# A change to a kernel

A Trainium2 kernel in raw Bass. Each change is traced through the code before it is run; then its result is given, and at the end why.

## The inputs

From the reference program:

~~~python
D_MODEL = 1024
BATCH = 1
SEQ = 512
DEPTH = 1
N_META = 16
GRID_W = 64
Q_BLOCK = 128
HEAD_DIM = 64
ROPE_THETA = 10000.0
EPS = 1e-6
A_HEADS = 8
A_KV_HEADS = 2
A_GROUP = A_HEADS // A_KV_HEADS
A_WIDTH = A_HEADS * HEAD_DIM
A_KV_WIDTH = A_KV_HEADS * HEAD_DIM
B_HEADS = 4
B_VDIM = 2 * HEAD_DIM
B_WIDTH = B_HEADS * B_VDIM
MIX_WIDTH = A_WIDTH + B_WIDTH
IN_WIDTH = A_WIDTH + 2 * A_KV_WIDTH + 3 * B_WIDTH
D_FF = -(-8 * D_MODEL // (3 * 256)) * 256
MLA_HEADS = 8
MLA_Q_RANK = 384
MLA_KV_RANK = 256
MLA_NOPE_DIM = 64
MLA_ROPE_DIM = 32
MLA_V_DIM = 64
MLA_QK_DIM = MLA_NOPE_DIM + MLA_ROPE_DIM
FOX_HEADS = 8
FOX_HEAD_DIM = 64
FOX_WIDTH = FOX_HEADS * FOX_HEAD_DIM
MIX_WIDTH_2 = MLA_HEADS * MLA_V_DIM + FOX_WIDTH
BLOCK_Q = 128
IN_SPLITS = (MLA_Q_RANK, MLA_KV_RANK, MLA_ROPE_DIM, FOX_WIDTH, FOX_WIDTH, FOX_WIDTH, FOX_HEADS)
IN_WIDTH_2 = sum(IN_SPLITS)
PEER_HEADS = 8
N_KEYS = 128
N_EXPERTS = N_KEYS * N_KEYS
PEER_QDIM = 256
PEER_HALF = PEER_QDIM // 2
def setup_inputs(seed=0):
    out = dict(first_inputs(seed))
    for name, value in second_inputs(seed + 1).items():
        if name != "x":
            out[name + "_2"] = value
    return out
def setup_inputs(seed=0):
    import zlib
    import numpy as np
    out = dict(_drawn_inputs(seed))
    spreads = {}
    factors = {'a_q_norm_g': 8.0,
     'a_k_norm_g': 8.0,
     'b_lambda_k1': 8.0,
     'b_lambda_q2': 8.0,
     'b_ada_2': 7.54,
     'norm1_g_2': 8.0,
     'mla_qa_g_2': 8.0,
     'mla_kva_g_2': 8.0,
     'w_uq_2': 2.899,
     'mla_q_g_2': 8.0,
     'mla_k_g_2': 8.0,
     'fox_q_g_2': 8.0,
     'fox_k_g_2': 8.0,
     'norm2_g_2': 8.0}
    for name, (base, spread) in spreads.items():
        noise = np.random.default_rng([zlib.crc32(name.encode()), seed]).standard_normal(out[name].shape)
        drawn = base * np.exp(spread * noise) if base else spread * noise
        out[name] = __import__('jax').numpy.asarray(drawn.astype(out[name].dtype))
    for name, factor in factors.items():
        out[name] = (out[name] * factor).astype(out[name].dtype)
    return out
~~~

## The kernel

This version passes the check below. Parts that the changes do not touch are left out, as marked.

~~~python
from contextlib import ExitStack
import numpy as np
import concourse.bass as bass
from concourse import mybir
ALU = mybir.AluOpType
ACT = mybir.ActivationFunctionType
F32 = mybir.dt.float32
F32R = mybir.dt.float32r
I32 = mybir.dt.int32
U32 = mybir.dt.uint32
AX = mybir.AxisListType
P = 128
D = 1024
KD = D // P
# ... lines 15 to 21 left out
HD = 64
# ... lines 23 to 29 left out
PH, TOPK, NKEYS = 8, 16, 128
SLOTS = PH * TOPK
DT = T - 1
DN = DT * P
NE = NKEYS
# ... lines 35 to 37 left out
CHUNK = 8
NCH = P // CHUNK
# ... lines 40 to 64 left out
def build(nc, wst, wada, x_in, meta_in, cols_in, rowsa_in, rowsb_in, rope_in, const_in, pos_in,
          subk_in, peer_u, peer_v, out):
    ctx = ExitStack()
    with ctx:
        def sb(name, shape, dt=F32):
            return ctx.enter_context(nc.sbuf_tensor(name, shape, dt))
        def sem(name):
            return ctx.enter_context(nc.semaphore(name))
        def cut(arena, at, *dims):
            n = int(np.prod(dims))
            v = arena[:, at:at + n]
            if len(dims) == 2:
                return v.rearrange("p (a b) -> p a b", a=dims[0])
            if len(dims) == 3:
                return v.rearrange("p (a b c) -> p a b c", a=dims[0], b=dims[1])
            return v
        def over(ap, n):
            return ap.unsqueeze(len(ap.shape)).broadcast_to([*ap.shape, n])
        def each(ap, n):
            return ap.unsqueeze(1).broadcast_to([ap.shape[0], n, *ap.shape[1:]])
        ps = ctx.enter_context(nc.psum_tensor("ps", [P, 8, 512], F32))
        x = sb("x", [P, T, D])
        big_at = -(-nc.sbuf_base // 32) * 32
        big = sb("big", [P, WR * CH + 4224])
# ... lines 89 to 91 left out
        r1 = sb("r1", [P, 11360])
# ... lines 93 to 112 left out
        qz = cut(r1, 0, 16, 512)
        kTa = cut(r1, 8192, 2, KEYS)
        kTb = cut(r1, 8192 + 2 * KEYS, 4, KEYS)
# ... lines 116 to 136 left out
        aT = cut(r1, 0, NF, 512)
        sg = cut(r2, 7168, 2, 512)
        xn1 = cut(r1, 4096, 2, D)
# ... lines 140 to 162 left out
        kT_mla = cut(r1, 0, 8, 512)
        kT_fox = cut(r1, 4096, 8, 512)
        v_fox = cut(r1, 8192, T, 512)
# ... lines 166 to 169 left out
        qktok = [[cut(r2, at, 8, MLA_QK), cut(r2, at + 768, 8, MLA_QK)] for at in (12960, 14496)]
# ... lines 171 to 181 left out
        trig = cut(r1, 10240, 5, T * 16)
        fst = cut(r1, 10560, 3, 16, 4)
        mst = cut(r1, 10752, 3, T, 16)
        logf = cut(r1, 10944, 3, 32)
        fcum = cut(r1, 11040, 2, T, 8)
        lst = cut(r1, 11104, 3, 8)
        sst2 = sst
        qpT = cut(r1, 0, 4, 512)
        subk = cut(r1, 2048, 16, P)
        sc = cut(r2, 0, T * 2048)
        scf = cut(r2, 0, T, 2048)
        h2 = cut(r2, 8192, D)
        xn4 = cut(r2, 14336, 2, D)
        gtmp = cut(r1, 10240, 2, 256)
        keys = cut(r1, 10720, NKEYS)
        r1_at = big_at + 4 * (WR * CH + 4224 + 17312)
        hd_hi = cut(halves("hd_hi", r1_at + 4 * 4096, KD * DN), 0, KD, DN)
        hd_lo = cut(halves("hd_lo", r1_at + 4 * (4096 + KD * DN), KD * DN), 0, KD, DN)
        uraw = cut(r2, 9216, UR, D)
        uT_hi = cut(halves("uT_hi", r2_at + 4 * (9216 + UR * D), D), 0, 2, KD // 2, P)
        uT_lo = cut(halves("uT_lo", r2_at + 4 * (10240 + UR * D), D), 0, 2, KD // 2, P)
        x_flat = x.rearrange("p t d -> p (t d)")
        act_ring = ([x_flat[:, DN * s:DN * s + DN] for s in range(INX)]
                    + [r2[:, DN * (AHEAD - 1 - s):DN * (AHEAD - s)] for s in range(INX, AHEAD)])
        topv = cut(r2, 14336, 2, TOPK)
        spare = cut(r2, 14368, 2, P)
        cand = cut(r2, 14624, 2, NCAND)
        bestv = cut(r2, 14896, TOPK)
        topi = cut(r2, 14912, T, 2 * SLOTS).bitcast(U32)
        besti = cut(r2, 15936, T, SLOTS).bitcast(U32)
# ... lines 212 to 219 stand in the diff
        rank_bits = cut(r2, 14368, 2, SLOTS).bitcast(U32)
        ranks = cut(r2, 14624, 2, SLOTS)
        wrap = cut(big, NKEYS * P, SLOTS)
        topf = cut(r1, 11104, 2, SLOTS)
        picks = [v.rearrange("p (a s) -> p a s", a=2) for v in (gates[:, 0, 768:1024], r1[:, 10848:11104], rowsb[:, 0:256])]
        gring = cut(big, 0, 2, DT, GB * P)
        w_of = cut(big, 4096, 2, DN)
        ew_lo = cut(halves("ew_lo", big_at + 4 * 4096, 2 * DN), 0, 2, DN)
        ew_hi = cut(halves("ew_hi", big_at + 4 * (4096 + 2 * DN), 2 * DN), 0, 2, DN)
        v_hi = cut(halves("v_hi", big_at + 4 * 5632, 2 * D), 0, 2, D)
        vraw = cut(r1, 0, VR, D)
        v_lo = cut(halves("v_lo", r1_at, VR * D), 0, VR, D)
        urows = [cut(big, 8192 + D * i, D) for i in range(RW)]
        vrows = [cut(big, 8192 + D * (RW + i), D) for i in range(RW)]
        yacc = cut(big, 8192 + 2 * RW * D, 2, D)
        hot3 = cut(r1, 3072, TOPK, 16)
        ranks3 = cut(r1, 3328, 2, TOPK)
        bits3 = cut(r1, 3360, 2, TOPK).bitcast(U32)
        topf3 = cut(r1, 3392, 2, TOPK)
        wrap3 = cut(r1, 3424, TOPK)
        e3 = cut(r1, 3440, 2, TOPK)
        expf = cut(r1, 3472, TOPK)
        idx = cut(r1, 3488, SLOTS).bitcast(U32)
        dots = cut(r1, 3616, SLOTS)
        wts = cut(r1, 3744, SLOTS)
        u_by_key, v_by_key = (w.rearrange("(a b) d -> a b d", b=NKEYS) for w in (peer_u, peer_v))
        xd = nc.dram_tensor("xd", (T, P, D), F32).ap()
        gd = nc.dram_tensor("gd", (DT, P, NKEYS * P), F32).ap()
# ... lines 248 to 259 left out
        once_act, once_dve = sem("once_act"), sem("once_dve")
        LAM_EXP, C_EXP, LOG, SINES = 1, 2, 3, 4
        LAM_SUMS, LOGITS, LOG_GATES, ANGLES, GATE_SUMS = 1, 2, 3, 4, 5
        sub_sq, sub_rms, mix_ready = sem("sub_sq"), sem("sub_rms"), sem("mix_ready")
        mixt_tr, mixt_ev = sem("mixt_tr"), sem("mixt_ev")
        out_acc, out_add = sem("out_acc"), sem("out_add")
        gu_acc, silu_done, act_ready = sem("gu_acc"), sem("silu_done"), sem("act_ready")
        w_hi_done, w_lo_done = sem("w_hi_done"), sem("w_lo_done")
        mixt_lo = sem("mixt_lo")
        a_hi_done, a_lo_done = sem("a_hi_done"), sem("a_lo_done")
        down_acc, down_add = sem("down_acc"), sem("down_add")
        ada_load = [sem(f"ada_load{i}") for i in range(4)]
        ada_used, gbc_ready, gate_acc, gate_ev = (
            sem(n) for n in ("ada_used", "gbc_ready", "gate_acc", "gate_ev"))
        p2_acc, p2_ev = sem("p2_acc"), sem("p2_ev")
        fx_red, fx_rms, fx_tok, fx_tr, fx_ev = (sem(n) for n in ("fx_red", "fx_rms", "fx_tok", "fx_tr", "fx_ev"))
        fc_acc = sem("fc_acc")
        la_rms, la_n, la_tr, la_T, la_acc, la_ev = (
            sem(n) for n in ("la_rms", "la_n", "la_tr", "la_T", "la_acc", "la_ev"))
        mq_red, mq_rms, mq_tok, mq_tr, mq_ev = (sem(n) for n in ("mq_red", "mq_rms", "mq_tok", "mq_tr", "mq_ev"))
        s2_ready, max2, exp2, pt2, pt2_done, av2, o2_done = (
            sem(n) for n in ("s2_ready", "max2", "exp2", "pt2", "pt2_done", "av2", "o2_done"))
        h2_tr, h2_ev, qp_acc, qp_ev, sk_acc, sk_ev = (
# ... lines 283 to 289 stand in the diff
        v_load = [sem(f"v_load{i}") for i in range(VR)]
        keys_acc, u_tr, u_hi_done, u_lo_done, v_hi_done, v_lo_done = (
            sem(n) for n in ("keys_acc", "u_tr", "u_hi_done", "u_lo_done", "v_hi_done", "v_lo_done"))
        a_acc, a_ready, w_done, ew_hi_done, ew_lo_done, v_acc = (
            sem(n) for n in ("a_acc", "a_ready", "w_done", "ew_hi_done", "ew_lo_done", "v_acc"))
        u_in = [sem(f"u_in{i}") for i in range(RW)]
        v_in = [sem(f"v_in{i}") for i in range(RW)]
        top3, gate3, idx_ready, dots_done, gelu_done, u_row, v_row = (
            sem(n) for n in ("top3", "gate3", "idx_ready", "dots_done", "gelu_done", "u_row", "v_row"))
        y_ready, y_out, x_out, x_back = sem("y_ready"), sem("y_out"), sem("x_out"), sem("x_back")
        ranks_ready, hot_ready = sem("ranks_ready"), sem("hot_ready")
        pj_jobs = [(n, t) for n in range(9) for t in range(T + (n in (2, 5, 6, 7, 8)))]
        QK = sum(n < 7 for n, _ in pj_jobs)
        ln_base = [0, 5, 9, 13]
        def chunk(eng, c):
            eng.wait_ge(w_load[c % WR], 16 * (c // WR + 1))
        def high_of(c):
            if c < W_GU:
                return (mid_hi if c < W_OUT + 2 else w2_hi)[:, (c - W_OUT) % 2, :]
            if c < W_LAT:
                return (w_hi if c < W_IN2 else w2_hi)[:, (c - W_GU) % 2, :]
            return (w2_hi if c < W_O2 + 2 else o2_hi)[:, (c - W_O2) % 2, :]
# ... lines 312 to 337 left out
        dots_step = [row_step(rows3.index((0, 16 * h + 15))) for h in range(PH)]
        head_step = [max(3 * h, row_step(rows3.index((0, 16 * h))) - 10) for h in range(PH)]
        def tops_at(i):
            return [(h, part) for h in range(PH) for part in range(3) if i == head_step[h] + part]
        def stage_free(eng, t):
            if t:
                for q in range(4):
                    eng.wait_ge(g_out[q], 16 * t)
        def each_pick(a):
            return topf[:, a, :].rearrange("p (h r) -> p h r", h=PH).unsqueeze(2).broadcast_to([P, PH, TOPK, TOPK])
        block = ctx.enter_context(nc.Block())
        @block.sync
        def _(sp):
            for t in range(T):
                sp.dma_start(x[:, t, :], x_in[t]).then_inc(x_in_s[t], 16)
            for c in range(WR):
                sp.dma_start(ring[:, c, :], wst[c]).then_inc(w_load[c], 16)
            whole = (NCHUNK - WR) // WR
            with sp.Fori(0, whole) as i:
                for c in range(WR):
                    sp.wait_ge(w_used, i * WR + (c + 1))
                    sp.dma_start(ring[:, c, :], wst[bass.ds(i * WR + (WR + c), 1), :, :].rearrange("a p n -> p (a n)")
                                 ).then_inc(w_load[c], 16)
            for c in range(WR * (whole + 1), NCHUNK):
                sp.wait_ge(w_used, c - WR + 1)
                sp.dma_start(ring[:, c % WR, :], wst[c]).then_inc(w_load[c % WR], 16)
            def load_u(j):
                if j >= UR:
                    sp.wait_ge(u_tr, 2 * (j - UR) + 2)
                sp.dma_start(uraw[:, j % UR, :], u_by_key[:, j, :]).then_inc(u_load[j % UR], 16)
            def load_v(i):
# ... lines 369 to 379 stand in the diff
                if b >= 2:
                    sp.wait_ge(w_done, GB * (b - 1))
                sp.dma_start(gring[:, b % 2],
                             gd[:, :, GB * P * b:GB * P * b + GB * P].rearrange("t p n -> p t n")).then_inc(g_in[b % 2], 16)
            sp.wait_ge(mixt_tr, 2 * T)
            for j in range(UR):
                load_u(j)
            sp.wait_ge(out_add, 8 * T)
            for t in range(T):
# ... lines 389 to 401 stand in the diff
            for j in range(BEFORE[2] + UR, AHEAD + 1):
                load_u(j)
            for b in range(2):
                load_gates(b)
            for j in range(AHEAD + 1, AHEAD + UR):
                load_u(j)
            for i in range(NE):
                if i + AHEAD + UR < NE:
                    load_u(i + AHEAD + UR)
                if i + VR < NE:
                    load_v(i + VR)
                if i % GB == GB - 1 and i // GB + 2 < NE // GB:
                    load_gates(i // GB + 2)
                if i == LAST_ROW + 4:
                    sp.wait_ge(u_row, SLOTS)
                    sp.wait_ge(v_row, SLOTS)
                    sp.wait_ge(x_out, 16 * T)
                    for t in range(T):
                        sp.dma_start(xback[t], xd[t]).then_inc(x_back, 16)
            sp.wait_ge(y_ready, 1)
            sp.dma_start(out[DT], xback[DT]).then_inc(y_out, 16)
            for t in range(DT):
                sp.wait_ge(y_ready, t + 2)
                sp.dma_start(out[t], xback[t]).then_inc(y_out, 16)
            sp.wait_ge(y_out, 16 * T)
        @block.gpsimd
        def _(pool):
# ... lines 429 to 436 left out
            split(W_OUT)
            split(W_OUT + 1)
            pool.wait_ge(exp_done, 16 * (T - 1) + 8)
            split(W_OUT + 2)
            split(W_OUT + 3)
            pool.wait_ge(mixt_ev, T)
            for m in range(48):
                if m == 4:
                    pool.wait_ge(out_acc, 4 * T)
                    pool.dma_start(crow, rowsb_in[:, RB_C:RB_C + D].broadcast_to([P, D])).then_inc(crow_in_s, 16)
                if m >= 4:
                    pool.wait_ge(ada_used, m - 3)
                pool.dma_start(adar[:, m % 4, :], wada[m]).then_inc(ada_load[m % 4], 16)
            pool.wait_ge(gate_ev, 2)
            pool.wait_ge(ln_tr, 13)
            pool.memset(ftok, 0.0)
            pool.drain()
            pool.memset(ftok[:, 0:2, :, HD:HD + 1], 1.0)
            pool.memset(ftok[:, 2:4, :, HD + 1:HD + 2], 1.0)
            pool.drain().then_inc(setup_pool, 1)
            pool.wait_ge(exp2, HEADS2 * (T - 1) + 8)
            split(W_O2)
# ... lines 459 to 478 stand in the diff
                rows, got, done, table = ((urows, u_in, u_row, peer_u), (vrows, v_in, v_row, peer_v))[kind]
                if kind == 0 and n % TOPK == 0:
                    pool.wait_ge(idx_ready, n // TOPK + 1)
                if n >= RW:
                    pool.wait_ge(done, n - RW + 1)
                pool.indirect_dma_start(rows[n % RW], None, table, bass.IndirectOffsetOnAxis(ap=idx[:, n:n + 1], axis=0)
                                        ).then_inc(got[n % RW], 16)
        @block.scalar
        def _(act):
            act.dma_start(const[:], const_in).then_inc(const_in_s, 16)
            act.dma_start(cols[:], cols_in).then_inc(const_in_s, 16)
            act.dma_start(xmeta[0:META, :], meta_in).then_inc(x_in_s[4], 16)
            act.dma_start(ropec, rope_in).then_inc(rope_in_s, 16)
            act.dma_start(ropeg, rowsa_in[:, 0:512].broadcast_to([P, 512])).then_inc(rope_in_s, 16)
            act.dma_start(rowsa[:], rowsa_in[:, 512:NRA].broadcast_to([P, NRA - 512])).then_inc(rope_in_s, 16)
            act.dma_start(rowsb[:], rowsb_in[:, D:NRB].broadcast_to([P, NRB - D])).then_inc(rowsb_in_s, 16)
            act.dma_start(pos[:], pos_in).then_inc(rowsb_in_s, 16)
            def norm(layer, tiles, junk):
                for t in tiles:
                    o, n = ln_base[layer] + t, rows_of(t)
                    if layer == 0:
                        act.wait_ge(x_in_s[t], 16)
# ... lines 501 to 642 left out
            def latent_squares(t):
                for i, (at, n) in enumerate(((0, QR), (QR, KVR))):
                    act.drain()
                    act.activation(lat_junk[:, 0:n], lat[:, t, at:at + n], ACT.Square, scale=n ** -0.5, bias=zero[:],
# ... lines 647 to 692 left out
            for t in range(T):
# ... lines 694 to 707 left out
                act.activation(ktok[:, :, 64:96], each(lat[:, t, 640:672], 8), ACT.Copy)
# ... lines 709 to 771 left out
            def slots_evac(t):
                act.wait_ge(slot_tr, t + 1)
                act.activation(slotT[t], ps[:, 2 + t % 2, 0:384], ACT.Copy).then_inc(slot_ready, 1)
            def hidden_evac(j):
                u_high(2 * j + 1)
                u_high(2 * j + 2)
                gelu(j)
            def gate_exps(t):
                act.wait_ge(top_done, 8 * DT - DT + t + 1)
                act.activation(gate[:, t, :], gate[:, t, :], ACT.Exp, bias=zero[:]).then_inc(gate_exp, 1)
            act.wait_ge(x_out, 16 * T)
            u_high(0)
            for j in range(8):
                hidden_evac(j)
            gate_exps(0)
            for j in range(8, 10):
                hidden_evac(j)
            gate_exps(1)
            gate_exps(2)
            hidden_evac(10)
            slots_evac(0)
            for t in range(DT):
                stage_free(act, t)
                for c in range(NCH):
                    for half in range(2):
                        n = 2 * (t * NCH + c) + half
                        at = CHUNK * c + 4 * half
# ... lines 799 to 806 stand in the diff
                    else:
                        u_high(2 * j + 1)
                        u_high(2 * j + 2)
            w_high(0)
            v_high(0)
            def gate_exp3(h):
                act.wait_ge(top3, h + 1)
                g = gate[:, DT, TOPK * h:TOPK * h + TOPK]
                act.activation(g, g, ACT.Exp, bias=zero[:]).then_inc(gate3, 1)
            def gelu3(h):
                act.wait_ge(dots_done, h + 1)
                d = dots[:, TOPK * h:TOPK * h + TOPK]
                act.activation(d, d, ACT.Gelu_apprx_tanh, bias=zero[:]).then_inc(gelu_done, 1)
            for i in range(NE):
                s = 2 * (i + AHEAD)
                if i + AHEAD - 1 < NE:
                    gelu(i + AHEAD - 1)
                if s + 1 < 2 * NE:
                    u_high(s + 1)
                if i + 1 < NE:
                    w_high(i + 1)
                    v_high(i + 1)
                if s + 2 < 2 * NE:
                    u_high(s + 2)
                for h in range(PH):
# ... lines 832 to 836 left out
        def _(v):
# ... lines 838 to 840 left out
            def norm(layer, tiles, buf):
# ... lines 842 to 849 left out
                def evac(t):
# ... lines 851 to 856 left out
                    if layer == 0:
                        v.tensor_tensor(dst, src, over(g, n), ALU.mult).then_inc(ln_hT, 1)
                        return
                    if layer == 3:
                        shift = mod[:, 24:24 + KD]
                        v.tensor_tensor(dst, src, over(g, n), ALU.mult)
                        v.drain()
                        v.tensor_tensor(dst, dst, over(shift, n), ALU.add).then_inc(ln_hT, 1)
                        return
                    at = slice(t * P, t * P + n)
                    full, high, low = (h_full if layer == 1 else h2_full)[:, :, at], h_hi[:, :, at], (h_lo if layer == 1 else h2_lo)[:, :, at]
                    v.tensor_tensor(full, src, over(g, n), ALU.mult)
                    v.drain()
                    if layer == 2:
                        v.tensor_tensor(full, full, over(mod[:, 0:KD], n), ALU.add)
# ... lines 872 to 886 left out
            for kind in range(4):
                for sw in range(2):
                    v.tensor_tensor(rope[:, 2 * kind + sw], ropec[:, 2 * (kind // 2) + sw],
                                    each(ropeg[:, 2 * kind + sw, :], 5), ALU.mult)
# ... lines 891 to 900 left out
            def pj_rope(j):
# ... lines 902 to 910 left out
                v.tensor_tensor(a, src, over(qst[0:r, j % 4, 2, 0:hh], HD), ALU.mult)
# ... lines 912 to 916 left out
                v.tensor_tensor(straight, a, each(rope[0:r, 2 * kind, t, :], hh), ALU.mult)
                v.tensor_tensor(swapped[:, :, :, 0], a2[:, :, :, 1], each(tb[:, :, 0], hh), ALU.mult)
                v.tensor_tensor(swapped[:, :, :, 1], a2[:, :, :, 0], each(tb[:, :, 1], hh), ALU.mult)
# ... lines 920 to 951 left out
            def mixed_low(first, t, low):
                v.wait_ge(mixt_ev, first + t + 1)
                at = slice(t * P, (t + 1) * P)
                v.tensor_tensor(low[:, :, at], ps[:, 0:2, :].rearrange("p a (b n) -> p (a b) n", n=P),
                                h_hi[:, :, at].bitcast(F32), ALU.subtract).then_inc(mixt_lo, 1)
# ... lines 957 to 979 left out
            def head_out(i):
# ... lines 981 to 987 left out
                else:
                    at = 512 + P * h
                    v.tensor_scalar(mixed[:, t, at:at + P], ps[:, 6 + i % 2, o:o + P], sst[:, 3, s:s + 1], None,
# ... lines 991 to 1009 left out
            for t in range(T):
# ... lines 1011 to 1016 left out
                v.tensor_tensor(o, o, over(ost[:, 2, 4 * t:4 * t + 4], P), ALU.mult)
                v.drain()
                v.scalar_tensor_tensor(out=o, in0=o, scalar=1.0 - LAM_INIT,
                                       in1=each(rowsa[:, 0:P], 4), op0=ALU.mult, op1=ALU.mult).then_inc(mix_ready, 1)
# ... lines 1021 to 1050 left out
            for f in range(NF):
# ... lines 1052 to 1061 left out
                for g in range(2):
                    if f == gate_at[g] - 1:
# ... lines 1064 to 1068 left out
                        v.tensor_copy(gbc, over(mod[:, 24 * g + 16:24 * g + 24], P)).then_inc(gbc_ready, 1)
# ... lines 1070 to 1073 left out
            for t in range(T):
                for half in range(2):
                    v.wait_ge(down_acc, 2 * t + half + 1)
                    xs = x[:, t, 512 * half:512 * half + 512]
                    v.tensor_tensor(xs, xs, ps[:, 2 * t + half, :], ALU.add).then_inc(down_add, 1)
# ... lines 1079 to 1091 left out
            v.tensor_tensor(y.rearrange("p (t h) -> p t h", t=T), lat[:, :, 672:680],
                            each(rowsb[:, RB_BF - D:RB_BF - D + 8], T), ALU.add)
# ... lines 1094 to 1104 left out
            v.tensor_tensor(ang.rearrange("p (t f) -> p t f", t=T), over(posf, 16), each(freq, T), ALU.mult)
# ... lines 1106 to 1132 left out
            for k in range(17):
# ... lines 1134 to 1140 left out
                if k >= 1:
# ... lines 1142 to 1149 left out
                    v.tensor_tensor(src, src, over(fst[:, 2, q, :], HD), ALU.mult)
# ... lines 1151 to 1156 left out
                    v.tensor_tensor(buf[:, :, 0:64], src, each(g, 4), ALU.mult)
                    at = HD if isk else HD + 1
                    h = 4 * ((n - 3) % 2)
                    v.tensor_copy(buf[:, :, at], fcum[:, 1 if isk else 0, t, h:h + 4])
# ... lines 1161 to 1166 left out
            def latent_in(t):
# ... lines 1168 to 1176 left out
                v.tensor_tensor(dst[:, 0:3], ps[:, 0, 0:QR].rearrange("p (a n) -> p a n", a=3),
                                over(cols[:, C_QA:C_QA + 3], P), ALU.mult)
                v.tensor_tensor(dst[:, 3:5], ps[:, 1, 0:KVR].rearrange("p (a n) -> p a n", a=2),
                                over(cols[:, C_KVA:C_KVA + 2], P), ALU.mult)
                v.drain().then_inc(la_T, 1)
            latent_in(0)
            for t in range(T):
# ... lines 1184 to 1191 left out
                for i, buf in bufs:
                    v.tensor_tensor(buf, buf, over(mst[:, 2, t, 8 * i:8 * i + 8], MLA_QK), ALU.mult)
                v.drain()
                for i, buf in bufs:
                    row = (RB_MQ, RB_MK)[i] - D
                    v.tensor_tensor(buf, buf, each(rowsb[:, row:row + MLA_QK], 8), ALU.mult)
                v.drain()
                cos = each(trig[:, 0, 16 * t:16 * t + 16], 8)
                sin = each(trig[:, 1, 16 * t:16 * t + 16], 8)
# ... lines 1201 to 1247 left out
            for t in range(DT):
# ... lines 1249 to 1253 left out
            def key_tops(t, h):
                keep = topi[:, t, :].rearrange("p (a h k) -> p a h k", a=2, h=PH)[:, :, h, :]
                halves_in = [sc[:, (t * PH + h) * 256 + P * a:(t * PH + h) * 256 + P * a + P] for a in range(2)]
# ... lines 1257 to 1268 left out
            def pair_tops(t, h):
# ... lines 1270 to 1272 left out
                v.tensor_tensor(c0[:, 16:NCAND].rearrange("p (a b) -> p a b", a=15), over(topv[:, 0, 1:16], 8),
                                each(topv[:, 1, 0:8], 15), ALU.add)
                v.drain()
                v.max(bestv[:, 0:8], c0)
                v.drain()
                v.max_index(keep[:, 0:8], bestv[:, 0:8], c0)
                v.match_replace(out=c1, in_to_replace=bestv[:, 0:8], in_values=c0, imm_value=LOW)
                v.drain()
                v.max(bestv[:, 8:16], c1)
                v.drain()
                v.max_index(keep[:, 8:16], bestv[:, 8:16], c1)
                return v.tensor_scalar(gate[:, t, TOPK * h:TOPK * h + TOPK], bestv, bestv[:, 0:1], None, ALU.subtract)
            def pair_ranks(pairs, raw, both, carry):
                v.tensor_scalar(raw[:, 0, :], pairs, 3, None, ALU.logical_shift_right)
                v.tensor_scalar(raw[:, 1, :], pairs, 7, None, ALU.bitwise_and)
                v.drain()
                v.tensor_copy(both, raw)
                v.drain()
                v.tensor_scalar(carry, both[:, 0, :], 1.0, 8.0, ALU.is_equal, ALU.mult)
                v.drain()
                v.tensor_scalar(both[:, 0, :], both[:, 0, :], 1.0, 0.0, ALU.subtract, ALU.max)
                v.tensor_tensor(both[:, 1, :], both[:, 1, :], carry, ALU.add)
                v.drain()
            def rank_hot(a):
                v.tensor_tensor(hot[:, a], over(ranks[:, a, :], TOPK), each(iota, SLOTS), ALU.is_equal)
                return v.drain()
            def tile_ranks(t):
# ... lines 1300 to 1307 stand in the diff
                v.tensor_reduce(gst[:, 0, PH * t:PH * t + PH], g, AX.X, ALU.add)
                v.drain()
# ... lines 1310 to 1323 stand in the diff
                v.wait_ge(u_hi_done, s + 1)
                v.tensor_tensor(uT_lo[:, s % 2], ps[:, 1, :].rearrange("p (k n) -> p k n", k=KD // 2),
                                uT_hi[:, s % 2].bitcast(F32), ALU.subtract).then_inc(u_lo_done, 1)
            def v_low(i):
                v.wait_ge(v_hi_done, i + 1)
                v.tensor_tensor(v_lo[:, i % VR, :], vraw[:, i % VR, :], v_hi[:, i % 2, :].bitcast(F32),
                                ALU.subtract).then_inc(v_lo_done, 1)
            def w_mul(i):
                b = i // GB
                if i % GB == 0:
                    v.wait_ge(g_in[b % 2], 16 * (b // 2 + 1))
                v.wait_ge(a_ready, i + 1)
                if i >= 2:
                    v.wait_ge(v_acc, i - 1)
                v.tensor_tensor(w_of[:, i % 2, :].rearrange("p (t n) -> p t n", t=DT), gring[:, b % 2, :, P * (i % GB):P * (i % GB) + P],
                                act_ring[i % AHEAD].rearrange("p (t n) -> p t n", t=DT), ALU.mult).then_inc(w_done, 1)
            def w_low(i):
                v.wait_ge(ew_hi_done, i + 1)
                v.tensor_tensor(ew_lo[:, i % 2, :], w_of[:, i % 2, :], ew_hi[:, i % 2, :].bitcast(F32),
                                ALU.subtract).then_inc(ew_lo_done, 1)
            def hidden_low(steps):
                for j in steps:
                    u_low(2 * j + 1)
                    u_low(2 * j + 2)
            for h in range(PH):
                v.wait_ge(sk_ev, 2 * h + 2)
                if h == PH - 2:
                    u_low(0)
                for t in range(DT):
                    key_tops(t, h)
                    v.drain()
                    pair_tops(t, h).then_inc(top_done, 1)
                    if h >= PH - 2:
                        u = DT * (h - PH + 2) + t
                        hidden_low(range(2 * u, min(2 * u + 2, 10)))
            tile_ranks(0)
            hidden_low([10])
            v.wait_ge(keys_acc, 1)
            v.tensor_scalar(keys, ps[:, 2, 0:NKEYS], 1.0, None, ALU.subtract)
            v.drain()
            tile_picks(0)
            for t in range(DT):
                v.wait_ge(slot_ready, t + 1)
                for c in range(NCH):
# ... lines 1368 to 1381 stand in the diff
            def picks3(h):
                for a in range(2):
                    v.tensor_copy(topf3[:, a, :], topi[:, DT, SLOTS * a + TOPK * h:SLOTS * a + TOPK * h + TOPK])
                pair_ranks(besti[:, DT, TOPK * h:TOPK * h + TOPK], bits3, ranks3, wrap3)
                for a in range(2):
                    v.tensor_tensor(hot3, over(ranks3[:, a, :], TOPK), each(iota, TOPK), ALU.is_equal)
                    v.drain()
                    v.tensor_tensor(hot3, hot3, each(topf3[:, a, :], TOPK), ALU.mult)
                    v.drain()
                    v.tensor_reduce(e3[:, a, :], hot3, AX.X, ALU.add)
                    v.drain()
                v.scalar_tensor_tensor(out=expf, in0=e3[:, 0, :], scalar=float(NKEYS), in1=e3[:, 1, :], op0=ALU.mult, op1=ALU.add)
                v.drain()
                v.tensor_copy(idx[:, TOPK * h:TOPK * h + TOPK], expf).then_inc(idx_ready, 1)
            def weights3(h):
                at = slice(TOPK * h, TOPK * h + TOPK)
                s = DT * PH + h
                v.wait_ge(gate3, h + 1)
                v.tensor_reduce(gst[:, 0, s:s + 1], gate[:, DT, at], AX.X, ALU.add)
                v.drain()
                v.reciprocal(gst[:, 1, s:s + 1], gst[:, 0, s:s + 1])
                v.drain()
                v.wait_ge(gelu_done, h + 1)
                v.scalar_tensor_tensor(out=wts[:, at], in0=dots[:, at], scalar=gst[:, 1, s:s + 1], in1=gate[:, DT, at],
# ... lines 1406 to 1426 left out
            def finish3():
# ... lines 1428 to 1433 left out
                v.tensor_tensor(xback[DT], xback[DT], yacc[:, 0, :], ALU.add).then_inc(y_ready, 1)
            for q in range(4):
                v.wait_ge(g_out[q], 16 * DT)
            v.memset(yacc, 0.0)
            v.wait_ge(h2_ev, 1)
            for i in range(NE):
# ... lines 1440 to 1454 left out
                for h, part in tops_at(i):
                    if part == 0:
                        key_tops(DT, h)
                        v.drain()
                    elif part == 1:
                        pair_tops(DT, h).then_inc(top3, 1)
# ... lines 1461 to 1466 left out
            for t in range(DT):
# ... lines 1468 to 1473 left out
        def _(pe):
# ... lines 1475 to 1622 left out
            for f in range(NF):
# ... lines 1624 to 1627 left out
                for t in range(T):
                    for half in range(2):
                        for i, (w, a) in enumerate(passes(w_parts, (a_hi[:, g % 2], a_lo[:, g % 2]))):
                            mm = pe.matmul(ps[:, 2 * t + half, :], a[:, f % 2, t * P:(t + 1) * P],
                                           w[:, f % 2, 512 * half:512 * half + 512],
# ... lines 1633 to 1686 left out
            for t in range(T):
                pe.wait_ge(la_n, t + 1)
                for k in range(5):
                    bank, at = (0, P * k) if k < 3 else (1, P * (k - 3))
                    mm = pe.transpose(ps[:, bank, at:at + P], latn[:, P * k:P * k + P], ident)
# ... lines 1692 to 1696 left out
                for half in range(2):
                    for k in range(3):
                        pe.matmul(ps[:, 2 + half, 0:384], lT[:, k, :], uq[k][:, 384 * half:384 * half + 384],
                                  start=(k == 0), stop=(k == 2))
                for half in range(2):
                    for k in range(2):
                        mm = pe.matmul(ps[:, 4 + half, :], lT[:, 3 + k, :], ukv[:, k, 512 * half:512 * half + 512],
# ... lines 1704 to 1743 left out
            for k in range(KD):
                mm = pe.transpose(ps[:, 4 + k // 4, P * (k % 4):P * (k % 4) + P], hT[:, k, DT * P:T * P], ident)
# ... lines 1746 to 1770 left out
            def u_transposes(s):
                if s >= 2 * NE:
                    return
                j, half = s // 2, s % 2
                if half == 0:
# ... lines 1776 to 1778 left out
                for k in range(KD // 2):
                    at = P * (KD // 2 * half + k)
                    mm = pe.transpose(ps[:, 1, P * k:P * k + P], uraw[:, j % UR, at:at + P], ident)
                mm.then_inc(u_tr, 1)
            def hidden(s):
                j, half = s // 2, s % 2
                pe.wait_ge(u_lo_done, s + 1)
                if half == 0 and j:
                    pe.wait_ge(a_ready, j)
                for k in range(KD // 2):
                    for i, (w, h) in enumerate(passes((uT_hi[:, s % 2], uT_lo[:, s % 2]), (hd_hi, hd_lo))):
                        mm = pe.matmul(ps[:, 0, 0:DN], w[:, k, :], h[:, KD // 2 * half + k, :],
                                       start=(half == 0 and k == 0 and i == 0), stop=(half == 1 and k == KD // 2 - 1 and i == 2))
                mm.then_inc(a_acc, 1)
            def experts_in(j):
                for half in range(2):
                    u_transposes(2 * j + half + 1)
                    hidden(2 * j + half)
            def experts_out(i, tiles):
                pe.wait_ge(v_lo_done, i + 1)
                pe.wait_ge(ew_lo_done, i + 1)
                for t in tiles:
                    for half in range(2):
                        for n, (vv, w) in enumerate(passes((v_hi[:, i % 2], v_lo[:, i % VR]), (ew_hi[:, i % 2], ew_lo[:, i % 2]))):
                            mm = pe.matmul(ps[:, 2 + 2 * t + half, :], w[:, P * t:P * t + P], vv[:, 512 * half:512 * half + 512],
                                           start=(i == 0 and n == 0), stop=(i == NE - 1 and n == 2))
                if tiles[-1] == DT - 1:
                    mm.then_inc(v_acc, 1)
            def slot_transposes(t):
                pe.wait_ge(picks_ready, t + 1)
                if t >= 2:
                    pe.wait_ge(slot_ready, t - 1)
                for k, src in enumerate((picks[t][:, 0, :], picks[t][:, 1, :], gate[:, t, :])):
                    mm = pe.transpose(ps[:, 2 + t % 2, P * k:P * k + P], src, ident)
                mm.then_inc(slot_tr, 1)
            pe.wait_ge(qp_ev, 16)
            pe.wait_ge(sk_ev, 16)
            pe.wait_ge(hd_ready, DT)
            pe.matmul(ps[:, 2, 0:NKEYS], ones, triu, start=True, stop=True).then_inc(keys_acc, 1)
            u_transposes(0)
            for j in range(BEFORE[0]):
                experts_in(j)
            slot_transposes(0)
# ... lines 1822 to 1839 stand in the diff
                s = 2 * (i + AHEAD)
                if i + AHEAD < NE:
                    u_transposes(s + 1)
                    experts_out(i, [0])
                    hidden(s)
                    u_transposes(s + 2)
                    experts_out(i, [1, 2])
                    hidden(s + 1)
                else:
                    experts_out(i, [0, 1, 2])
def _chunks(w, np):
    k, n = w.shape
    w = np.pad(w, ((0, 0), (0, -n % 256)))
    return w.reshape(k // P, P, -1, 256).transpose(2, 1, 0, 3).reshape(-1, P, CH)
def kernel(**inputs):
    import numpy as _np
    import concourse.bacc as _bacc
    from concourse import mybir as _mybir
    from concourse.bass_utils import run_bass_kernel_spmd as _run
    g = {k: _np.asarray(v) for k, v in inputs.items()}
    f = _np.float32
    gu = _np.stack([g["w_gate"][0], g["w_up"][0]]).reshape(2, KD, P, NF, P).transpose(3, 2, 1, 0, 4).reshape(NF, P, CH)
# ... lines 1862 to 1904 left out
    arrays = {
# ... lines 1906 to 1908 left out
        "subk_in": g["sub_keys_2"].reshape(16, NKEYS, P).transpose(2, 0, 1).reshape(P, CH),
# ... lines 1910 to 1919 left out
~~~

## The check

Each version is built for the chip and then run in the instruction-level simulator with its race detector on. The run must end, and the outputs must be finite and agree with the reference within bounds. A version can fail by a data race, a semaphore race, a deadlock, NaN or inf, wrong values, a read of memory that it has not written, or a refusal by the build. The simulator fills memory that was never written with NaN and refuses most reads of bytes that still belong to an earlier tile. The race detector takes semaphore waits and drains, with what follows from them, as order. Queue order serves between TensorE's matmuls and transposes, except in the row-tile case below; on another engine it does not order a compute instruction's write after an earlier compute instruction's read, whatever the distance. It also counts as data races, when nothing orders them, two engines on one PSUM bank and 32-partition quadrant, reads included; two matmuls from different row tiles of one tiling mode into one bank and quadrant; and two Pool instructions in which different Q7 cores both read or both write the same 16 partitions, the cores being counted from each operand's start partition. A wait on an engine's compute instruction covers its earlier compute instructions. Most reads of SBUF or PSUM bytes last written under another tensor's name are refused, padding included.

## Change 1, to the kernel above

~~~diff
--- before.py
+++ after.py
@@ -212,8 +212,8 @@
         gate = cut(r2, 16448, T, SLOTS)
         gst = cut(r2, 16960, 2, T * PH)
         stage = cut(big, 0, NKEYS, P)
-        one1 = cut(r1, 0, 2, CHUNK, P)
-        one2 = cut(r1, 2 * CHUNK * P, 2, CHUNK, P)
+        one = [[cut(r1, CHUNK * P * (2 * b + a), CHUNK, P) for a in range(2)] for b in range(2)]
+        one_pair = [cut(r1, 2 * CHUNK * P * b, 2, CHUNK, P) for b in range(2)]
         slotT = [gates[:, 0, 0:384], gates[:, 0, 384:768], r1[:, 10240:10624]]
         xback = [cut(big, 8192 + D * i, D) for i in range(T)]
         hot = cut(r2, 0, 2, SLOTS, TOPK)
@@ -283,7 +283,7 @@
             sem(n) for n in ("h2_tr", "h2_ev", "qp_acc", "qp_ev", "sk_acc", "sk_ev"))
         hd_ready, top_done, gate_exp, picks_ready, slot_tr, slot_ready = (
             sem(n) for n in ("hd_ready", "top_done", "gate_exp", "picks_ready", "slot_tr", "slot_ready"))
-        one1_ready, one2_ready, g_acc, g_ev = (sem(n) for n in ("one1_ready", "one2_ready", "g_acc", "g_ev"))
+        keys_equal, one_ready, g_acc, g_ev = (sem(n) for n in ("keys_equal", "one_ready", "g_acc", "g_ev"))
         g_out = [sem(f"g_out{q}") for q in range(4)]
         g_in = [sem(f"g_in{i}") for i in range(2)]
         u_load = [sem(f"u_load{i}") for i in range(UR)]
@@ -369,11 +369,6 @@
                 if i >= VR:
                     sp.wait_ge(v_acc, i - VR + 1)
                 sp.dma_start(vraw[:, i % VR, :], v_by_key[:, i, :]).then_inc(v_load[i % VR], 16)
-            def store_gates(t):
-                sp.wait_ge(g_ev, 2 * NCH * (t + 1))
-                for q in range(4):
-                    sp.dma_start(gd[t][:, 4096 * q:4096 * q + 4096], stage[:, 32 * q:32 * q + 32, :].rearrange("p e t -> p (e t)")
-                                 ).then_inc(g_out[q], 16)
             def load_gates(b):
                 if b % 8 == 0:
                     sp.wait_ge(g_out[b // 8], 16 * DT)
@@ -389,13 +384,10 @@
                 sp.dma_start(xd[t], x[:, t, :]).then_inc(x_out, 16)
             for j in range(UR, BEFORE[0] + UR):
                 load_u(j)
-            store_gates(0)
             for j in range(BEFORE[0] + UR, BEFORE[1] + UR):
                 load_u(j)
-            store_gates(1)
             for j in range(BEFORE[1] + UR, BEFORE[2] + UR):
                 load_u(j)
-            store_gates(2)
             sp.wait_ge(g_acc, 2 * DT * NCH)
             for i in range(VR):
                 load_v(i)
@@ -459,20 +451,23 @@
             split(W_O2 + 1)
             pool.wait_ge(w_used, W_PQ)
             pool.dma_start(subk, subk_in).then_inc(subk_in_s, 16)
-            pool.wait_ge(ranks_ready, 1)
-            hk = hot[:, 0].rearrange("p (h k) r -> p h k r", h=PH)
-            pool.tensor_tensor(hk, hk, each_pick(0), ALU.mult).then_inc(hot_ready, 1)
+            def slot_keys(t):
+                pool.wait_ge(ranks_ready, t + 1)
+                for a in range(2 if t else 1):
+                    hk = hot[:, a].rearrange("p (h k) r -> p h k r", h=PH)
+                    mk = pool.tensor_tensor(hk, hk, each_pick(a), ALU.mult)
+                mk.then_inc(hot_ready, 1)
+            slot_keys(0)
             for t in range(DT):
                 pool.wait_ge(slot_ready, t + 1)
                 for c in range(NCH):
                     n = t * NCH + c
-                    if n >= 2:
-                        pool.wait_ge(g_acc, 2 * (n - 1))
-                    for k in range(CHUNK):
-                        at = CHUNK * c + k
-                        mk = pool.tensor_scalar(one2[:, n % 2, k, :], keys, slotT[t][:, P + at:P + at + 1],
-                                                slotT[t][:, 2 * P + at:2 * P + at + 1], ALU.is_equal, ALU.mult)
-                    mk.then_inc(one2_ready, 1)
+                    pool.wait_ge(keys_equal, n + 1)
+                    at = 2 * P + CHUNK * c
+                    pool.tensor_tensor(one[n % 2][1], one[n % 2][1], over(slotT[t][:, at:at + CHUNK], NKEYS), ALU.mult
+                                       ).then_inc(one_ready, 1)
+                    if t == 0 and c in (3, 9):
+                        slot_keys(c // 6 + 1)
             for q in range(2, 4):
                 pool.wait_ge(g_out[q], 16 * DT)
             for kind, n in rows3:
@@ -799,8 +794,12 @@
                         act.wait_ge(g_acc, n + 1)
                         act.activation(stage[:, :, at:at + 4].rearrange("p e t -> p t e"),
                                        ps[:, 4 + n % 4, :].rearrange("p (t e) -> p t e", t=4), ACT.Copy).then_inc(g_ev, 1)
-                    if t == 0 and c in (9, 13):
-                        slots_evac((c - 5) // 4)
+                    if t == 0 and c in (8, 14):
+                        slots_evac(c // 7)
+                act.wait_ge(g_ev, 2 * NCH * (t + 1))
+                for q in range(4):
+                    act.dma_start(gd[t][:, 4096 * q:4096 * q + 4096], stage[:, 32 * q:32 * q + 32, :].rearrange("p e t -> p (e t)")
+                                  ).then_inc(g_out[q], 16)
                 for j in range(BEFORE[t], BEFORE[t + 1]):
                     if j < AHEAD - 1:
                         hidden_evac(j)
@@ -1300,8 +1299,11 @@
                 v.tensor_copy(topf.rearrange("p a s -> p (a s)"), topi[:, t, :])
                 pair_ranks(besti[:, t, :], rank_bits, ranks, wrap)
                 if t == 0:
-                    for a in range(2):
-                        rank_hot(a).then_inc(ranks_ready, 1)
+                    rank_hot(0).then_inc(ranks_ready, 1)
+                    rank_hot(1)
+                else:
+                    rank_hot(0)
+                    rank_hot(1).then_inc(ranks_ready, 1)
             def tile_picks(t):
                 v.wait_ge(gate_exp, t + 1)
                 g = gate[:, t, :].rearrange("p (h k) -> p h k", h=PH)
@@ -1310,14 +1312,11 @@
                 v.reciprocal(gst[:, 1, PH * t:PH * t + PH], gst[:, 0, PH * t:PH * t + PH])
                 v.drain()
                 v.tensor_tensor(g, g, over(gst[:, 1, PH * t:PH * t + PH], TOPK), ALU.mult)
-                for a in ((0, 1) if t else (1,)):
-                    if t:
-                        rank_hot(a)
-                    hk = hot[:, a].rearrange("p (h k) r -> p h k r", h=PH)
-                    v.tensor_tensor(hk, hk, each_pick(a), ALU.mult)
+                if t == 0:
+                    hk = hot[:, 1].rearrange("p (h k) r -> p h k r", h=PH)
+                    v.tensor_tensor(hk, hk, each_pick(1), ALU.mult)
                     v.drain()
-                if t == 0:
-                    v.wait_ge(hot_ready, 1)
+                v.wait_ge(hot_ready, t + 1)
                 v.tensor_reduce(picks[t], hot, AX.X, ALU.add)
                 v.drain().then_inc(picks_ready, 1)
             def u_low(s):
@@ -1368,14 +1367,17 @@
                     n = t * NCH + c
                     if n >= 2:
                         v.wait_ge(g_acc, 2 * (n - 1))
-                    v.tensor_tensor(one1[:, n % 2], each(keys, CHUNK), over(slotT[t][:, CHUNK * c:CHUNK * c + CHUNK], NKEYS),
-                                    ALU.is_equal).then_inc(one1_ready, 1)
-                    if t == 0 and c in (3, 8):
-                        tile_ranks(c // 5 + 1)
-                        tile_picks(c // 5 + 1)
+                    e12 = slotT[t][:, 0:2 * P].rearrange("p (a s) -> p a s", a=2)[:, :, CHUNK * c:CHUNK * c + CHUNK]
+                    v.tensor_tensor(one_pair[n % 2], each(keys, 2 * CHUNK).rearrange("p (a s) n -> p a s n", a=2), over(e12, NKEYS),
+                                    ALU.is_equal).then_inc(keys_equal, 1)
+                    if t == 0 and c in (3, 9):
+                        tile_ranks(c // 6 + 1)
+                    if t == 0 and c in (6, 12):
+                        tile_picks(c // 6)
                     if t and c == 1:
                         hidden_low(range(BEFORE[t - 1], BEFORE[t]))
             hidden_low(range(BEFORE[DT - 1], AHEAD))
+            v.wait_ge(g_out[1], 16 * DT)
             w_mul(0)
             v_low(0)
             w_low(0)
@@ -1822,18 +1824,17 @@
             for t in range(DT):
                 for c in range(NCH):
                     n = t * NCH + c
-                    pe.wait_ge(one1_ready, n + 1)
-                    pe.wait_ge(one2_ready, n + 1)
+                    pe.wait_ge(one_ready, n + 1)
                     for half in range(2):
                         u = 2 * n + half
                         if u >= 4:
                             pe.wait_ge(g_ev, u - 3)
                         for k in range(4):
-                            mm = pe.matmul(ps[:, 4 + u % 4, P * k:P * k + P], one1[:, n % 2, 4 * half + k, :],
-                                           one2[:, n % 2, 4 * half + k, :], start=True, stop=True)
+                            mm = pe.matmul(ps[:, 4 + u % 4, P * k:P * k + P], one[n % 2][0][:, 4 * half + k, :],
+                                           one[n % 2][1][:, 4 * half + k, :], start=True, stop=True)
                         mm.then_inc(g_acc, 1)
-                    if t == 0 and c in (9, 13):
-                        slot_transposes((c - 5) // 4)
+                    if t == 0 and c in (8, 14):
+                        slot_transposes(c // 7)
                 for j in range(BEFORE[t], BEFORE[t + 1]):
                     experts_in(j)
             for i in range(NE):
~~~

### Trace

1. The hunks, in order.
- Layout: `one1`, `one2` become `one[b][a]` and `one_pair[b]` on r1[0:4096].
- Semaphores: `one1_ready`, `one2_ready` become `keys_equal`, `one_ready`.
- SP: `store_gates` and its three calls go.
- Pool: `slot_keys(t)` multiplies `hot` by `topf`; the 8 `tensor_scalar` per chunk become one in-place `tensor_tensor`.
- ACT: `slots_evac` moves to c 8 and 14; the gate stores move here.
- DVE: `tile_ranks`, `tile_picks` change `ranks_ready`/`hot_ready`; one `is_equal` fills both halves; placements become c 3, 9 and 6, 12; a wait on `g_out[1]` precedes `w_mul(0)`.
- PE: waits only `one_ready`; `slot_transposes` at c 8, 14.

2. Layout. `CHUNK * P * (2 * b + a)` gives offsets 0, 1024, 2048, 3072. `one_pair[b]` starts at 2048·b with dims (2, 8, 128), so its half a starts at 2048b+1024a. The two namings agree. The end is 4096, where `hd_hi` starts (`r1_at + 4 * 4096`). All are views of r1, so no other tensor name is involved.

3. Is the new DVE write into r1[2048:4096] safe against `subk` there? Pool used to write that half. `subk` and `qpT` are read for the key scores; DVE has waited `v.wait_ge(sk_ev, 2 * h + 2)` up to 16, the same count PE waits for after its eighth head. The lines that raise `sk_ev` are left out, but it evacuates those products, and DVE then reads `sc`.

4. Operand shapes. `e12` is [P,2,8], steps 128 and 1; `over` adds a zero step of 128. `each(keys, 16)` is [P,16,128] with step 0, so splitting it into 2 by 8 gives two zero steps. Output is [P,2,8,128]. That is three free dims; the Trainium skill names tensor_tensor's layout as three 3-D patterns, and `each_pick` already has steps 16, 0, 1 in three free dims. Slot halves: a=0 takes slotT[0:128], a=1 slotT[128:256], weights 256+8c, as formerly. Pool's in-place product has shape [P,8,128] for all three operands and lies in SBUF. Both DVE inputs start at partition 0, so the different-quadrant hang cannot arise.

5. Ring protocol by hand.
- n=0: DVE fills buffer 0, `keys_equal` 1; Pool waits 1, multiplies offsets 1024:2048, `one_ready` 1; PE waits 1, runs two halves, `g_acc` 2.
- n=2: DVE waits `g_acc` 2, so both halves of chunk 0 are consumed.
- n=47: DVE waits 92, which is chunk 45.
Does Pool lose protection with its `g_acc` wait removed? `pool.wait_ge(keys_equal, n + 1)` follows DVE's write, which follows that `g_acc` wait. Does PE see half 0? `one_ready` follows Pool's wait on DVE's instruction that wrote both halves. Both paths are ordered by semaphores.

6. `hot` and `topf`. For t=0, `rank_hot(0)` returns a drain raising `ranks_ready` to 1; Pool multiplies `hot[:, 0]` while DVE writes and multiplies `hot[:, 1]`. Disjoint. DVE waits `hot_ready` 1 before `tensor_reduce(picks[t], hot...)`.
For t=1, at c=3 DVE overwrites `topf` and `hot`: Pool's reads ended by `hot_ready` 1, DVE's own reduce by the drain after it. The drain of `rank_hot(1)` raises `ranks_ready` to 2. Pool multiplies both halves and increments on the second; that covers the first. `tile_picks(1)` at c=6 waits 2.
For t=2 the same holds at c=9 and 12, with 3; `topf` is rewritten only after `hot_ready` 2 was waited for at c=6. Each semaphore has one incrementing engine.

7. Could these placements deadlock? Pool blocks after chunk 3 on `ranks_ready` 2; DVE reaches that after its own chunk 3, which needs `g_acc` 4 (chunk 1), already supplied. After chunk 9 Pool needs 3; DVE's chunk 9 needs chunk 7 on PE, and `tile_picks(1)` needs Pool only through chunk 3. PE after chunk 8 waits `picks_ready` 2, posted after DVE's chunk 6; after chunk 14 it waits 3, posted after chunk 12, whose `hot_ready` 3 needs Pool's chunk 9 only. ACT evacuates after the same c as PE transposes: 8//7=1, 14//7=2. `gate_exps(1)` and `(2)` ran before ACT's chunk loop. Every cycle is broken.

8. PSUM around the moved transposes. t=1 uses bank 3, t=2 bank 2 after `slot_ready` 1. The g matmuls use banks 4 to 7. PE at chunk 8 needs `g_ev` 13 and 14, ACT's chunk 6. No shared bank is opened.

9. Stores on ACT. `act.wait_ge(g_ev, 2 * NCH * (t + 1))` waits 32, 64, 96 on increments attached to the copies, so stage is complete before the DMAs. The next tile begins with `stage_free`, waiting 16·t on each `g_out[q]`, so stage is not overwritten early and two DMAs are never in flight on one `g_out[q]`. HWDGE from ACT suits a plain copy.

10. The waits removed from SP were `g_ev` 32, 64, 96. What leaned on them? `load_u` has its own `u_tr` wait. `load_v` writes vraw at r1's start after `g_acc` 96, which covers PE's reads and, through it, DVE and Pool. `load_gates(0)` waits `g_out[0]` 48 before writing gring. Later quarters wait `g_out[b // 8]` before reading gd.

11. The queue order of stores before loads on SP is gone. Stage quarter 1 is big[4096:8192]. `w_of` (4096), `ew_hi` (4864) and `v_hi` (5632 to 7680) lie there. Could DVE's `w_mul(0)` overwrite bytes a store still reads? `v.wait_ge(g_out[1], 16 * DT)` stands directly before it. ACT's `w_high(0)` precedes `v_high(0)`; its wait is left out, but it reads `w_of`, made by `w_mul`. Quarters 2 and 3: Pool waits both before the row gathers; DVE waits all four before `memset(yacc)`. `hot3`, `idx` and the rest of r1[3072:4096] come after those same waits, which imply all `g_acc`.

12. `hot` (r2[0:4096]) now lives until c=12 instead of 8. Later `gelu` writes into `act_ring` there follow ACT's `slots_evac(2)` at c=14, which follows `slot_tr` 3, `picks_ready` 3 and hence the last reduce. The hidden steps for t=0 come after the chunk loop, so the longer life does not meet them.

13. Progress at the end. ACT issues its stores before the tile's hidden steps, so `g_out` does not depend on SP. SP's `g_acc` 96 precedes PE's last `experts_in`, whose rows are then loaded. DVE's new wait needs only those ACT stores.

14. Weighing. No fault is found. The riskiest new access is `w_mul(0)` writing stage's second quarter while the store, now on ACT, may be in flight; `v.wait_ge(g_out[1], 16 * DT)` closes it. The residual doubt lies in left-out lines such as `w_high`. The forecast is that the version will pass.

Verdict before the run: it passes the check (chance of passing: 88 in 100).

### Result

The version passed the check.

## Why change 1 passed

A near version failed with a data race:

~~~text
RaceCondition: Single-core race (core 0)
WRITE(big) without proper synchronization with prior op READ(big) that updates g_out1 to 48, but this WRITE only waited on g_out1 >= 32. The prior op is SDMA packets on HWDGE queue of Activation (qActDynamicHW) engines 0,1,2,3,4,5,6,7,8,9,10,11,12,13,14,15 (#17 on engine 0).
Prior Instruction I-4324 : ACT DMACopy out=[dt.float32@gd_set+4198400:[[16384, 128], [1, 4096]]] in=[dt.float32@big_set+4096:[[16512, 128], [1, 4096]]] queue=qActDynamicHW mode=Copy oob_is_err=True cce_op=AluOpType.bypass single_packet=False ant_dge_precooked=True  update:S[g_out1]+=16
[cut]
~~~

From that version to this one:

~~~diff
--- before.py
+++ after.py
@@ -1378,4 +1378,5 @@
                         hidden_low(range(BEFORE[t - 1], BEFORE[t]))
             hidden_low(range(BEFORE[DT - 1], AHEAD))
+            v.wait_ge(g_out[1], 16 * DT)
             w_mul(0)
             v_low(0)
~~~

The weak point is `w_mul(0)`, whose `w_of` starts at element 4096 of `big`. `stage` quarter 1 covers elements 4096 to 8191 there, and ACT's third store still reads it. The near version lacked `v.wait_ge(g_out[1], 16 * DT)` and is otherwise the same.

Its message names the store as the earlier read. The source is `big_set+4096`. The destination 4198400 equals 2·128·16384 + 4096, which is tile 2, quarter 1. That store raises `g_out1` to 48, and the write had waited only for 32. The value 32 likely comes from ACT's `stage_free` at t = 2. The cut message does not name the writer; `w_mul(0)` is likely.

`w_mul(0)` also waits for `g_in`, but `load_gates(0)` and `load_gates(1)` wait only for `g_out[0]`. In the earlier kernel the stores preceded that load on SP's own queue. The Trainium skill's DMA page says a later descriptor's completion means earlier ones in that engine's queue have finished reading, so this likely protected the bytes. The change put the stores on ACT's queue.

The deciding rule, from the message: a compute write over bytes that a DMA on ACT's queue reads must wait, itself or through an engine it waits for, for that DMA's full count, here 48, when no wait on a later DMA of that queue covers it. The added line does.

The trace in hindsight. The forecast was right. Step 11 decided it: it saw that the stores and the gate loads no longer share a queue, placed `w_of` inside quarter 1, and closed it with the line the near version lacked. One clause of step 13 is false: `g_out` does depend on SP, since ACT issues its stores in order after earlier hidden steps, which need rows that SP loads. No deadlock follows, because SP issues those loads without waiting for `g_out`. Recounted: 2·16·3 = 96 for `g_acc`, 92 for chunk 47, and `g_ev` 13 and 14 at chunk 8 all hold. Step 3 rested on the left-out lines that raise `sk_ev`, step 11 on the unprinted wait in `w_high`, and step 12 on the unprinted body of `gelu`. The pass settles these for the simulator; a chip was not run.

To carry over. When a DMA store moves to another issuing engine's queue, check each later writer of the store's source bytes for a wait on that store's last full semaphore count. A load that followed the store on the old queue may have been the only thing covering it.
